# A change to a kernel

A Trainium2 kernel in Tile for eight cores. Each change is traced through the code before it is run; then its result is given, and at the end why.

## The inputs

From the reference program:

~~~python
D_MODEL = 1024
BATCH = 1
SEQ = 512
DEPTH = 2
CHUNK = 64
D_MIX = D_MODEL
D_CONV = D_MIX // 2
D_POOL = D_MIX - D_CONV
CONV_HEADS = 8
CONV_WIDTH = 31
POOL_WINDOWS = (2, 4, 8, 16)
N_POOL_GROUPS = len(POOL_WINDOWS)
POOL_GROUP = D_POOL // N_POOL_GROUPS
D_IN = 2 * D_CONV + D_POOL
PEER_HEADS = 8
N_KEYS = 128
N_EXPERTS = N_KEYS * N_KEYS
D_KEY = 256
D_HALF = D_KEY // 2
PEER_TOPK = 16
PEER_BLOCK = 128
EPS = 1e-6
kernel_name = "hybrid_conv_pool_peer_encoder"
_drawn_inputs = setup_float32
def setup_float32(seed: int = 0) -> dict:
    key = jax.random.key(0)
    ks = jax.random.split(key, 24)
    f32 = jnp.float32
    D = D_MODEL
    def nrm(k, shape, scale):
        return jax.random.normal(k, shape, f32) * scale
    return {
        "x": nrm(ks[0], (BATCH, SEQ, D), 1.0),
        "c": nrm(ks[1], (BATCH, D), 1.0),
        "w_ada": nrm(ks[2], (DEPTH, D, 6 * D), 0.5 * D ** -0.5),
        "b_ada": nrm(ks[3], (DEPTH, 6 * D), 0.02),
        "norm1_g": 1.0 + nrm(ks[4], (DEPTH, D), 0.05),
        "norm2_g": 1.0 + nrm(ks[5], (DEPTH, D), 0.05),
        "w_in": nrm(ks[6], (DEPTH, D, D_IN), D ** -0.5),
        "w_out": nrm(ks[7], (DEPTH, D_MIX, D), D_MIX ** -0.5),
        "conv_w": nrm(ks[8], (DEPTH, CONV_WIDTH, D_CONV), CONV_WIDTH ** -0.5),
        "conv_b": nrm(ks[9], (DEPTH, D_CONV), 0.02),
        "conv_ln_g": 1.0 + nrm(ks[10], (DEPTH, D_CONV), 0.05),
        "conv_ln_b": nrm(ks[11], (DEPTH, D_CONV), 0.02),
        "pool_w": nrm(ks[12], (DEPTH, N_POOL_GROUPS, POOL_GROUP, POOL_GROUP), POOL_GROUP ** -0.5),
        "pool_b": nrm(ks[13], (DEPTH, N_POOL_GROUPS, POOL_GROUP), 0.02),
        "pool_scale": 1.0 + nrm(ks[14], (DEPTH, D_POOL), 0.1),
        "peer_wq": nrm(ks[15], (DEPTH, D, PEER_HEADS * D_KEY), D ** -0.5),
        "peer_keys": nrm(ks[16], (DEPTH, PEER_HEADS, 2, N_KEYS, D_HALF), D_HALF ** -0.5),
        "peer_u": nrm(ks[17], (DEPTH, N_EXPERTS, D), D ** -0.5),
        "peer_v": nrm(ks[18], (DEPTH, N_EXPERTS, D), (PEER_HEADS * PEER_TOPK) ** -0.5),
        "final_g": 1.0 + nrm(ks[19], (D,), 0.05),
    }
def setup_float32(seed=0):
    import zlib
    import numpy as np
    out = dict(_drawn_inputs(seed))
    spreads = {}
    factors = {'norm1_g': 3.355,
     'norm2_g': 8.0,
     'conv_b': 8.0,
     'conv_ln_g': 5.498,
     'conv_ln_b': 8.0,
     'pool_b': 8.0,
     'peer_wq': 2.858,
     'peer_keys': 2.828,
     'peer_u': 3.158,
     'peer_v': 2.842}
    for name, (base, spread) in spreads.items():
        noise = np.random.default_rng([zlib.crc32(name.encode()), seed]).standard_normal(out[name].shape)
        drawn = base * np.exp(spread * noise) if base else spread * noise
        out[name] = __import__('jax').numpy.asarray(drawn.astype(out[name].dtype))
    for name, factor in factors.items():
        out[name] = (out[name] * factor).astype(out[name].dtype)
    return out
def setup_inputs():
    return {k: jnp.asarray(v).astype(jnp.bfloat16) for k, v in setup_float32(0).items()}
~~~

## The kernel

This version passes the check below. Parts that the changes do not touch are left out, as marked.

~~~python
from contextlib import contextmanager
import numpy as np
import concourse.bass as bass
from concourse import mybir
from concourse.kernels.custom_comms.mesh import tile_mesh_allgather_device, tile_mesh_alltoall_device
AF = mybir.ActivationFunctionType
ALU = mybir.AluOpType
AX = mybir.AxisListType
F32 = mybir.dt.float32
BF = mybir.dt.bfloat16
F16 = mybir.dt.float16
U32 = mybir.dt.uint32
I32 = mybir.dt.int32
GROUPS = [list(range(8))]
EPS = 1e-6
LAG = 2
CORES = ("core_a", "core_b", "hbm")
def input_shard_spec():
    return {
        "w_ada": (None, None, CORES),
        "b_ada": (None, CORES),
        "conv_w": (None, None, CORES),
        "conv_b": (None, CORES),
        "pool_w": (None, ("core_a", "core_b"), None, "hbm"),
        "pool_b": (None, ("core_a", "core_b"), "hbm"),
        "pool_scale": (None, CORES),
        "peer_u": (None, CORES, None),
        "peer_v": (None, CORES, None),
    }
def _core_table():
    t = np.zeros((8, 128, 24), np.float32)
    for r in range(8):
        g = r // 2
        w = 2 << g
        t[r, :, 0:4] = [1.0, float(g >= 1), float(g >= 2), float(g >= 3)]
        t[r, :, 4] = 1.0 / w
        t[r, :, 8:24] = 1.0 / np.minimum(np.arange(16) + 1.0, float(w))
    return t.reshape(8 * 128, 24)
def kernel(tc, ins, outs):
    nc = tc.nc
    P = nc.gpsimd
    out = outs[0]
    with tc.sbuf_pool(name="sb", bufs=1) as sb, tc.psum_pool(name="ps", bufs=1) as ps:
        def st(shape, dt, name, tag=None, bufs=None):
            kw = {}
            if tag is not None:
                kw["tag"] = tag
            if bufs is not None:
                kw["bufs"] = bufs
            return sb.tile(shape, dt, name=name, **kw)
        def pt(shape, dt, name, tag, bufs):
            return ps.tile(shape, dt, name=name, tag=tag, bufs=bufs)
        def gather(o, i, pat="R p f -> S p R f"):
            tile_mesh_allgather_device(tc, o, i, pat, replica_groups=GROUPS)
        def a2a(o, i):
            tile_mesh_alltoall_device(tc, o, i, replica_groups=GROUPS)
        def after(a, b):
            info = mybir.DependencyInfo(mybir.DependencyClass.NoSync, mybir.DependencyReason.DATA)
            tc.add_manual_dep(a.ins, b.ins.name, info, reason="order")
        class Ordered:
            def __init__(self):
                self.prev = None
            def _next(self, i):
                if self.prev is not None:
                    after(i, self.prev)
                self.prev = i
                return i
            def matmul(self, *a, **k):
                return self._next(nc.tensor.matmul(*a, **k))
            def transpose(self, *a, **k):
                return self._next(nc.tensor.transpose(*a, **k))
        T = Ordered()
        class Gated:
            def __init__(self, eng):
                self.eng = eng
                self.behind = []
            def __getattr__(self, name):
                f = getattr(self.eng, name)
                def call(*a, **k):
                    i = f(*a, **k)
                    for b in self.behind:
                        after(i, b)
                    return i
                return call
        V, S = Gated(nc.vector), Gated(nc.scalar)
        @contextmanager
        def gate(v, s=None):
            V.behind.append(v)
            if s is not None:
                S.behind.append(s)
            yield
            V.behind.pop()
            if s is not None:
                S.behind.pop()
        def hold(ap):
            w = nc.sync.dma_start(out=seen[0:1, 127:128], in_=ap.bitcast(BF))
            after(w, loads_i[-1])
            loads_i.append(w)
        loads = []
        seen = st([1, 128], BF, "seen")
        def load(dst, src):
            i = nc.sync.dma_start(out=dst, in_=src)
            if loads_i:
                after(i, loads_i[-1])
            if len(loads) >= LAG:
                info = mybir.DependencyInfo(mybir.DependencyClass.Sync, mybir.DependencyReason.DATA)
                tc.add_manual_dep(i.ins, loads[-LAG].ins.name, info, reason="pace")
            loads_i.append(i)
            loads.append(i)
        loads_i = []
        table = nc.inline_tensor(_core_table())
# ... lines 112 to 123 left out
        def load_wada(l):
            wada[l] = []
            n = 2 if l == 0 else 4
            for h in range(n):
                k = 8 // n
                w = st([128, k, 768], BF, f"wada{l}{h}", tag="aw" if l == 0 else "u", bufs=3)
                load(w[:], ins["w_ada"][l, 128 * k * h:128 * k * (h + 1), :].rearrange("(k p) n -> p k n", p=128))
                wada[l] += [w[:, i] for i in range(k)]
# ... lines 132 to 141 left out
        def load_small():
            nc.sync.dma_start(out=coret[:], in_=table[bass.ds(pid * 128, 128), :])
            for h in range(2):
                nc.sync.dma_start(out=rows[R_LG:R_LG + 16, 64 * h:64 * h + 64], in_=ins["conv_ln_g"].rearrange("l (b p) -> (l b) p", p=64))
                nc.sync.dma_start(out=rows[R_LB:R_LB + 16, 64 * h:64 * h + 64], in_=ins["conv_ln_b"].rearrange("l (b p) -> (l b) p", p=64))
            nc.sync.dma_start(out=rows[R_CB:R_CB + 2, 0:64], in_=ins["conv_b"][:, :])
            nc.sync.dma_start(out=rows[R_PB:R_PB + 2, 0:64], in_=ins["pool_b"].rearrange("l g p -> l (g p)"))
            nc.sync.dma_start(out=rows[R_PS:R_PS + 2, 0:64], in_=ins["pool_scale"][:, :])
            nc.sync.dma_start(out=rows[R_N2:R_N2 + 16, :], in_=ins["norm2_g"].rearrange("l (b p) -> (l b) p", p=128))
            nc.sync.dma_start(out=rows[R_FG:R_FG + 8, :], in_=ins["final_g"].rearrange("(b p) -> b p", p=128))
            for h in range(2):
                nc.sync.dma_start(out=cws[1][0:31, 64 * h:64 * h + 64], in_=ins["conv_w"][1])
# ... lines 154 to 173 left out
        P.iota(iotak[:], pattern=[[1, 16], [0, 16]], base=0, channel_multiplier=0, allow_small_or_imprecise_dtypes=True)
        xps = pt([128, 1024], BF, "xps", "pT", 1)
        for b in range(8):
            T.transpose(xps[:, 64 * b:64 * b + 64], xin[:, 128 * b:128 * b + 128], idb[0:64, 0:64])
        xv = xps[:, 0:512].rearrange("p (b t) -> p b t", t=64)
        xs = {}
        for c in range(2):
            xs[0, c] = st([128, 8, 32], F32, f"xT{c}", tag="x", bufs=4)
            V.tensor_copy(out=xs[0, c][:], in_=xv[:, :, 32 * c:32 * c + 32])
        vps = pt([128, 512], BF, "vps", "pG", 1)
        T.transpose(vps[:, 0:64], rowa[:], idb[0:64, 0:64])
        veca = st([128, 64], F32, "veca")
        V.tensor_copy(out=veca[:], in_=vps[:, 0:64])
        vec = st([128, 128], F32, "vec")
        def late_vecs():
            vp2 = pt([128, 512], BF, "vp2", "pG", 1)
            T.transpose(vp2[:, 0:128], rows[:], idb[:])
            V.tensor_copy(out=vec[:], in_=vp2[:, 0:128])
        cth = st([128, 8], F32, "cth")
        S.activation(cth[:], veca[:, R_C:R_C + 8], AF.Tanh, scale=0.5)
        cond = st([128, 8], F32, "cond")
        V.scalar_tensor_tensor(out=cond[:], in0=cth[:], scalar=1.0, in1=veca[:, R_C:R_C + 8], op0=ALU.add, op1=ALU.mult)
        condb = st([128, 8, 2], F16, "condb")
        V.tensor_copy(out=condb[:, :, 0], in_=cond[:])
        V.tensor_tensor(out=condb[:, :, 1], in0=cond[:], in1=condb[:, :, 0], op=ALU.subtract)
        mods = {}
        last = {}
        made = {}
        def make_mod(l):
            mp = pt([128, 512], F32, f"mp{l}", "pX", 2)
            for k in range(8):
                for cb in range(6):
                    last[f"mod{l}"] = T.matmul(mp[:, 2 * cb:2 * cb + 2], lhsT=wada[l][k][:, 128 * cb:128 * cb + 128], rhs=condb[:, k, :], start=(k == 0 and cb == 0), stop=(k == 7 and cb == 5))
                if k == 5:
                    yield
            mpc = st([128, 12], F32, f"mpc{l}")
            V.tensor_copy(out=mpc[:], in_=mp[:, 0:12])
            m6 = st([128, 6], F32, f"m6{l}")
            mv = mpc[:].rearrange("p (a b) -> p a b", b=2)
            V.tensor_tensor(out=m6[:], in0=mv[:, :, 0], in1=mv[:, :, 1], op=ALU.add)
            V.scalar_tensor_tensor(out=m6[:], in0=m6[:], scalar=0.5, in1=veca[:, R_B + 6 * l:R_B + 6 * l + 6], op0=ALU.mult, op1=ALU.add)
            mg = st([128, 8, 6], F32, f"mg{l}")
            made[l] = m6
            yield
            gather(mg[:], m6[:])
            mods[l] = m = st([128, 48], F32, f"mod{l}")
            src = mg[:].rearrange("p a b -> p (a b)")
            V.scalar_tensor_tensor(out=m[:, 8:16], in0=src[:, 8:16], scalar=1.0, in1=veca[:, R_N1 + 8 * l:R_N1 + 8 * l + 8], op0=ALU.add, op1=ALU.mult)
            V.tensor_copy(out=m[:, 0:8], in_=src[:, 0:8])
            yield src
        def finish_mod(l, src):
            m = mods[l]
            V.tensor_copy(out=m[:, 24:32], in_=src[:, 24:32])
            V.tensor_copy(out=m[:, 40:48], in_=src[:, 40:48])
            V.scalar_tensor_tensor(out=m[:, 32:40], in0=src[:, 32:40], scalar=1.0, in1=vec[:, R_N2 + 8 * l:R_N2 + 8 * l + 8], op0=ALU.add, op1=ALU.mult)
            V.tensor_scalar(out=m[:, 16:24], in0=src[:, 16:24], scalar1=0.5, scalar2=None, op0=ALU.mult)
        taps = {}
        def mix_taps(l):
            cps = pt([128, 1024], BF, f"cps{l}", "pT", 1)
            T.transpose(cps[:, 0:32], cws[l][:], idb[0:32, 0:32])
            cwt = st([128, 32], BF, f"cwt{l}", tag="cwt", bufs=2)
            V.tensor_scalar(out=cwt[:], in0=cps[:, 0:32], scalar1=0.5, scalar2=None, op0=ALU.mult)
            dg = st([128, 32, 64], BF, f"dg{l}", tag="dg", bufs=1)
            P.tensor_tensor(out=dg[:], in0=id2[:].unsqueeze(1).broadcast_to([128, 32, 64]), in1=cwt[:].unsqueeze(2).broadcast_to([128, 32, 64]), op=ALU.mult)
            taps[l] = dg
        def load_mix(l):
            w = {}
            w["wi"] = st([128, 8, 256], BF, f"wi{l}", tag="wi", bufs=1)
            src = ins["w_in"][l]
            load(w["wi"][:, :, 0:64], src[:, bass.ds(pid * 64, 64)].rearrange("(k p) n -> p k n", p=128))
            load(w["wi"][:, :, 64:128], src[:, bass.ds(pid * 64 + 512, 64)].rearrange("(k p) n -> p k n", p=128))
            load(w["wi"][:, :, 128:256], src[:, bass.ds((pid // 2) * 128 + 1024, 128)].rearrange("(k p) n -> p k n", p=128))
            w["pw"] = st([128, 64], BF, f"pw{l}", tag="pw", bufs=2)
            nc.sync.dma_start(out=w["pw"][:], in_=ins["pool_w"][l, 0])
            w["dg"] = taps[l]
            return w
        def load_wo(l):
            ts = []
            for q in range(2):
                w = st([128, 4, 1024], BF, f"wo{l}{q}", tag="aw", bufs=3)
                for h in range(2):
                    load(w[64 * h:64 * h + 64], ins["w_out"][l, 512 * h + 256 * q:512 * h + 256 * q + 256, :].rearrange("(r p) n -> p r n", p=64))
                ts.append(w)
            return ts
        def load_wq(l, j):
            w = st([128, 8, 512], BF, f"wq{l}{j}", tag="wv", bufs=4)
            for h in range(2):
                load(w[:, 4 * h:4 * h + 4], ins["peer_wq"][l, 512 * h:512 * h + 512, 512 * j:512 * j + 512].rearrange("(k p) n -> p k n", p=128))
            return w
        def load_v(l, j):
            w = st([128, 16, 256], BF, f"v{l}{j}", tag="wv", bufs=4)
            for h in range(2):
                load(w[:, 8 * h:8 * h + 8], ins["peer_v"][l, 1024 * h:1024 * h + 1024, 256 * j:256 * j + 256].rearrange("(e p) d -> p e d", p=128))
            return w
        uts = {0: [], 1: []}
        us = {0: [], 1: []}
        def load_u(l, j):
            w = st([128, 2, 1024], BF, f"u{l}{j}", tag="u", bufs=3)
            us[l].append(w)
            load(w[:], ins["peer_u"][l, 256 * j:256 * j + 256, :].rearrange("(q p) d -> p q d", p=128))
        def flip_u(l, n):
            for k in range(n):
                e = len(uts[l])
                w = us[l][e // 2]
                tp = pt([128, 1024], BF, f"tp{l}{e}", "pT" if e % 2 == 0 else "pG", 1)
                for b in range(8):
                    T.transpose(tp[:, 128 * b:128 * b + 128], w[:, e % 2, 128 * b:128 * b + 128], idb[:])
                uT = st([128, 8, 128], BF, f"uT{l}{e}", tag="uT", bufs=16)
                eng = V.tensor_copy if l == 1 and e % 3 == 2 else S.copy
                eng(out=uT[:].rearrange("p a b -> p (a b)"), in_=tp[:])
                uts[l].append(uT)
        nwarm = 0
        def warm(n):
            nonlocal nwarm
            nwarm += 1
            d = pt([128, 512], F32, f"warm{nwarm}", "pX", 2)
            for k in range(n):
                T.matmul(d[:], lhsT=idh[:], rhs=iotae[:, 0:32, :], start=True, stop=True)
        def load_keys(l):
            kn = st([128, 16, 128], BF, f"kn{l}", tag="s8", bufs=1)
            load(kn[:], ins["peer_keys"][l].rearrange("h p k d -> k (h p) d"))
            return kn
        def flip_keys(l, kn):
            kt = st([128, 16, 128], BF, f"kt{l}", tag="kt", bufs=1)
            for h in range(2):
                kp = pt([128, 1024], BF, f"kp{l}{h}", "pT" if h == 0 else "pG", 1)
                for j in range(8):
                    T.transpose(kp[:, 128 * j:128 * j + 128], kn[:, 8 * h + j, :], idb[:])
                S.copy(out=kt[:, 8 * h:8 * h + 8, :].rearrange("p a b -> p (a b)"), in_=kp[:])
            kts[l] = kt
        def rsqrt(v, name):
            n, w = v.shape[0], v.shape[1]
            def f(nm, dt=F32):
                return st([n, w], dt, f"{nm}{name}", tag=nm, bufs=1)
            ih, y, vh, t1 = f("rs_i", I32), f("rs_y"), f("rs_h"), f("rs_t")
            V.tensor_scalar(out=ih[:], in0=v.bitcast(I32), scalar1=1, scalar2=None, op0=ALU.logical_shift_right)
            V.tensor_scalar(out=y[:].bitcast(I32), in0=ih[:], scalar1=-1.0, scalar2=float(0x5F376908), op0=ALU.mult, op1=ALU.add)
            V.tensor_scalar(out=vh[:], in0=v, scalar1=-0.5, scalar2=None, op0=ALU.mult)
            for k in (1.50087896, 1.50000057):
                V.tensor_tensor(out=t1[:], in0=y[:], in1=y[:], op=ALU.mult)
                V.tensor_tensor(out=t1[:], in0=t1[:], in1=vh[:], op=ALU.mult)
                V.scalar_tensor_tensor(out=y[:], in0=t1[:], scalar=k, in1=y[:], op0=ALU.add, op1=ALU.mult)
            return y
        def bw(ap, w):
            return ap.unsqueeze(2).broadcast_to([ap.shape[0], ap.shape[1], w])
        def mean_sq(x, name):
            rp = pt([128, 512], F32, f"rp{name}", "pM", 1)
            T.matmul(rp[:, 0:32], lhsT=epsr[:], rhs=one1[:, 0:32], start=True, stop=False)
            sq = st([128, 8, 32], F32, f"sq{name}", tag="m", bufs=10)
            S.activation(sq[:], x, AF.Square)
            rd = st([128, 32], F32, f"rd{name}", tag="rd", bufs=2)
            last["rd"] = V.tensor_reduce(out=rd[:], in_=sq[:].rearrange("p b t -> p t b"), axis=AX.X, op=ALU.add)
            last[name + "r"] = T.matmul(rp[:, 0:32], lhsT=ones[:], rhs=rd[:], start=False, stop=True)
            return rp[:, 0:32]
        def norm_mod(x, a, b, name, rp, send):
            xa = st([128, 8, 32], F32, f"xa{name}", tag="m", bufs=10)
            after(V.tensor_tensor(out=xa[:], in0=x, in1=bw(a, 32), op=ALU.mult), last["rd"])
            r = rsqrt(rp, name)
            t = st([128, 8, 32], F32, f"t{name}", tag="m", bufs=10)
            V.tensor_tensor(out=t[:], in0=xa[:], in1=r[:].unsqueeze(1).broadcast_to([128, 8, 32]), op=ALU.mult)
            pair = st([128, 8, 2, 32], F16, f"pair{name}", tag="pair", bufs=2)
            if send is not None:
                hi = st([128, 8, 32], F16, f"hi{name}", tag="hi", bufs=2)
                V.tensor_tensor(out=hi[:], in0=t[:], in1=bw(b, 32), op=ALU.add)
                send(hi)
                S.copy(out=pair[:, :, 0, :], in_=hi[:])
                V.tensor_tensor(out=t[:], in0=t[:], in1=bw(b, 32), op=ALU.add)
                last["pair"] = V.tensor_tensor(out=pair[:, :, 1, :], in0=t[:], in1=hi[:], op=ALU.subtract)
            else:
                V.tensor_tensor(out=t[:], in0=t[:], in1=bw(b, 32), op=ALU.add)
                V.tensor_copy(out=pair[:, :, 0, :], in_=t[:])
                V.tensor_tensor(out=pair[:, :, 1, :], in0=t[:], in1=pair[:, :, 0, :], op=ALU.subtract)
            return pair
        hgs, yrs, pairs, sps, gts, kts = {}, {}, {}, {}, {}, {}
        def head(l, c, rp=None):
            m = mods[l]
            if rp is None:
                rp = mean_sq(xs[l, c][:], f"a{l}{c}")
            pair = norm_mod(xs[l, c][:], m[:, 8:16], m[:, 0:8], f"a{l}{c}", rp, None)
            hgs[l, c] = hg = st([128, 8, 512], F16, f"hg{l}{c}", tag="r8", bufs=2)
            gather(hg[:], pair[:].rearrange("p a i t -> p (a i t)"))
        def heads(l, rps):
            m = mods[l]
            ps2 = [norm_mod(xs[l, c][:], m[:, 8:16], m[:, 0:8], f"a{l}{c}", rps[c], None) for c in range(2)]
            for c in range(2):
                hgs[l, c] = st([128, 8, 512], F16, f"hg{l}{c}", tag="r8", bufs=2)
            with tc.collective(replica_groups=GROUPS, shared_outs=[hgs[l, 0][:], hgs[l, 1][:]], sems=2) as cc:
                for c in range(2):
                    inc = cc.remote_dma_broadcast_einops(hgs[l, c][:], ps2[c][:].rearrange("p a i t -> p (a i t)"), remote_sem=cc.sems[c], repeat="R p f -> S p R f")
                    cc.wait_inc(cc.sems[c], inc, acquire=[hgs[l, c][:]])
        def zproj(l, c, w, tag):
            hg = hgs[l, c]
            zs = []
            for nm, c0 in (("zc", 0), ("zq", 128)):
                z = pt([128, 512], F32, f"{nm}{l}{c}", tag, 2)
                for i in range(2):
                    for b in range(8):
                        j = T.matmul(z[:, 0:256], lhsT=w["wi"][:, b, c0:c0 + 128], rhs=hg[:, :, 64 * b + 32 * i:64 * b + 32 * i + 32], start=(i == 0 and b == 0), stop=(i == 1 and b == 7))
                zs.append(z[:, 0:256])
            last["z"] = j
            return zs
        hist = {}
        def mix_a(l, c, w, zs):
            zc, zq = zs
            zp = st([128, 272], F32, f"zp{l}{c}", tag="zp", bufs=2)
            up = st([128, 288], F16, f"up{l}{c}", tag="up", bufs=2)
            V.memset(up[:, 286:288], 0.0)
            if c == 0:
                V.memset(zp[:, 0:16], 0.0)
                V.memset(up[:, 0:30], 0.0)
            else:
                hz, hu = hist[l]
                V.tensor_copy(out=zp[:, 0:16], in_=hz[:, 256:272])
# ... lines 387 to 395 left out
            yield
            cv = pt([128, 512], F32, f"cv{l}{c}", "pX", 2)
            for k in range(0, 32, 2):
                last["cv"] = T.matmul(cv[:, 0:257], lhsT=w["dg"][:, k:k + 2, :], rhs=up[:, k:k + 257], start=(k == 0), stop=(k == 30))
# ... lines 400 to 416 left out
            yield
            pp = pt([128, 512], F32, f"pp{l}{c}", "pX", 2)
            for i in range(2):
                last["pp"] = T.matmul(pp[0:64, 0:256], lhsT=w["pw"][:], rhs=ph[:, i], start=(i == 0), stop=(i == 1))
# ... lines 421 to 439 left out
        def mix_b(l, c, wo):
            m = mods[l]
            yr = yrs[l, c]
            yv = yr[:, :, 0, :]
            yf = st([128, 8, 32], F32, f"yf{l}{c}", tag="m", bufs=10)
            def half_mean(src, nm):
                rd = st([128, 16], F32, f"{nm}r{l}{c}", tag="rd2", bufs=2)
                V.tensor_reduce(out=rd[:], in_=src.rearrange("p r t -> p t r"), axis=AX.X, op=ALU.add)
                o = pt([128, 512], F32, f"{nm}{l}{c}", "pM", 1)
                if nm == "va":
                    T.matmul(o[:, 0:16], lhsT=epsr[:], rhs=one1[:, 0:16], start=True, stop=False)
                last["stat"] = T.matmul(o[:, 0:16], lhsT=ones5[:], rhs=rd[:], start=(nm != "va"), stop=True)
                return o[:, 0:16]
            def bt(ap):
                return ap.unsqueeze(1).broadcast_to([128, 8, 16])
            mu = half_mean(yv, "mu")
            yc = st([128, 8, 16], F32, f"yc{l}{c}", tag="m", bufs=10)
            V.tensor_tensor(out=yc[:], in0=yv, in1=bt(mu), op=ALU.subtract)
            sq = st([128, 8, 16], F32, f"ysq{l}{c}", tag="m", bufs=10)
            S.activation(sq[:], yc[:], AF.Square)
            yield
            va = half_mean(sq[:], "va")
            V.tensor_tensor(out=yc[:], in0=yc[:], in1=bw(vec[:, R_LG + 8 * l:R_LG + 8 * l + 8], 16), op=ALU.mult)
            for h in range(2):
                S.copy(out=yf[64:128, :, 16 * h:16 * h + 16], in_=yr[64 * h:64 * h + 64, :, 1, :])
            r = rsqrt(va, f"l{l}{c}")
            V.tensor_tensor(out=yc[:], in0=yc[:], in1=bt(r[:]), op=ALU.mult)
            V.tensor_tensor(out=yc[:], in0=yc[:], in1=bw(vec[:, R_LB + 8 * l:R_LB + 8 * l + 8], 16), op=ALU.add)
            th2 = st([128, 8, 16], F32, f"th2{l}{c}", tag="m", bufs=10)
            S.activation(th2[:], yc[:], AF.Tanh, scale=0.5)
            for h in range(2):
                V.scalar_tensor_tensor(out=yf[0:64, :, 16 * h:16 * h + 16], in0=th2[64 * h:64 * h + 64], scalar=1.0, in1=yc[64 * h:64 * h + 64], op0=ALU.add, op1=ALU.mult)
            yy = st([128, 8, 2, 32], F16, f"yy{l}{c}", tag="pair", bufs=2)
            V.tensor_copy(out=yy[:, :, 0, :], in_=yf[:])
            last["yy"] = V.tensor_tensor(out=yy[:, :, 1, :], in0=yf[:], in1=yy[:, :, 0, :], op=ALU.subtract)
            yield
            mx = pt([128, 512], F32, f"mx{l}{c}", "pX", 2)
            for b in range(8):
                for q in range(8):
                    last["wo"] = T.matmul(mx[:, 64 * b:64 * b + 64], lhsT=wo[q // 4][:, q % 4, 128 * b:128 * b + 128], rhs=yy[:, q], start=(b == 0 and q == 0), stop=(b == 7 and q == 7))
            x1 = st([128, 8, 32], F32, f"x1{l}{c}", tag="x", bufs=4)
            V.tensor_reduce(out=x1[:], in_=mx[:].rearrange("p (b i t) -> p b t i", i=2, t=32), axis=AX.X, op=ALU.add)
            V.tensor_tensor(out=x1[:], in0=x1[:], in1=bw(m[:, 16:24], 32), op=ALU.mult)
            V.tensor_tensor(out=x1[:], in0=x1[:], in1=xs[l, c][:], op=ALU.add)
            xm[l, c] = x1
            yield
        xm = {}
        h2 = {}
        def norm2(l, c):
            m = mods[l]
            rp = mean_sq(xm[l, c][:], f"b{l}{c}")
            h2[l, c] = hg = st([128, 8, 256], F16, f"h2g{l}{c}", tag="r4", bufs=3)
            pairs[l, c] = norm_mod(xm[l, c][:], m[:, 32:40], m[:, 24:32], f"b{l}{c}", rp, lambda hi: gather(hg[:], hi[:].rearrange("p a t -> p (a t)")))
        def query(l, c, wq):
            pair = pairs[l, c]
            kt = kts[l]
            qs = []
            for g in range(2):
                qp = pt([128, 512], F32, f"qp{l}{c}{g}", "pX", 2)
                for j in range(8):
                    k = 8 * g + j
                    for b in range(8):
                        T.matmul(qp[:, 64 * j:64 * j + 64], lhsT=wq[k // 4][:, b, 128 * (k % 4):128 * (k % 4) + 128], rhs=pair[:, b], start=(b == 0), stop=(b == 7))
                qf = st([128, 8, 32], F32, f"qf{l}{c}{g}", tag="m", bufs=10)
                V.tensor_reduce(out=qf[:], in_=qp[:].rearrange("p (j i t) -> p j t i", i=2, t=32), axis=AX.X, op=ALU.add)
                qh = st([128, 8, 32], F16, f"qh{l}{c}{g}", tag="q", bufs=4)
                S.copy(out=qh[:], in_=qf[:])
                ql = st([128, 8, 32], F16, f"ql{l}{c}{g}", tag="q", bufs=4)
                V.tensor_tensor(out=ql[:], in0=qf[:], in1=qh[:], op=ALU.subtract)
                qs.append((qh, ql))
            yield
            sp = pt([128, 4, 128], F32, f"sp{l}{c}", "pS", 1)
            for h in range(8):
                hq, hh = h % 4, h // 4
                for p in range(2):
                    hp = 2 * h + p
                    for i in range(2):
                        last["sp"] = T.matmul(sp[32 * hq:32 * hq + 32, 2 * hh + p, :], lhsT=qs[hp // 8][i][:, hp % 8, :], rhs=kt[:, hp, :], start=(i == 0), stop=(i == 1), tile_position=(0, 32 * hq))
            sps[l, c] = sp
            yield
        pqhs = {}
        def select(l, c):
            sp = sps[l, c]
            tv = st([128, 4, 16], F32, f"tv{l}{c}", tag="tv", bufs=2)
            ti = st([128, 4, 16], U32, f"ti{l}{c}", tag="ti", bufs=2)
            for r in range(4):
                s2 = st([128, 128], F32, f"s2{l}{c}{r}", tag="s2", bufs=2)
                V.max(out=tv[:, r, 0:8], in_=sp[:, r, :])
                V.max_index(out=ti[:, r, 0:8], in_max=tv[:, r, 0:8], in_values=sp[:, r, :])
                V.match_replace(out=s2[:], in_to_replace=tv[:, r, 0:8], in_values=sp[:, r, :], imm_value=-3.0e38)
                V.max(out=tv[:, r, 8:16], in_=s2[:])
                V.max_index(out=ti[:, r, 8:16], in_max=tv[:, r, 8:16], in_values=s2[:])
            tif = st([128, 4, 16], F16, f"tif{l}{c}", tag="tif", bufs=2)
            V.tensor_copy(out=tif[:], in_=ti[:])
            yield
            comb = []
            for h2 in range(2):
                cb = st([128, 16, 16], F32, f"cb{l}{c}{h2}", tag="m", bufs=10)
                V.tensor_tensor(out=cb[:], in0=tv[:, 2 * h2, :].unsqueeze(2).broadcast_to([128, 16, 16]), in1=tv[:, 2 * h2 + 1, :].unsqueeze(1).broadcast_to([128, 16, 16]), op=ALU.add)
                comb.append(cb)
            bv = st([128, 2, 16], F32, f"bv{l}{c}", tag="bv", bufs=2)
            bj = st([128, 2, 16], U32, f"bj{l}{c}", tag="bj", bufs=2)
            for h2 in range(2):
                cf = comb[h2][:].rearrange("q a b -> q (a b)")
                c2 = st([128, 256], F32, f"c2{l}{c}{h2}", tag="c2", bufs=1)
                V.max(out=bv[:, h2, 0:8], in_=cf)
                V.max_index(out=bj[:, h2, 0:8], in_max=bv[:, h2, 0:8], in_values=cf)
                V.match_replace(out=c2[:], in_to_replace=bv[:, h2, 0:8], in_values=cf, imm_value=-3.0e38)
                V.max(out=bv[:, h2, 8:16], in_=c2[:])
                V.max_index(out=bj[:, h2, 8:16], in_max=bv[:, h2, 8:16], in_values=c2[:])
            sm = st([128, 2, 16], F32, f"sm{l}{c}", tag="sm", bufs=2)
            V.tensor_tensor(out=sm[:], in0=bv[:], in1=bv[:, :, 0:1].broadcast_to([128, 2, 16]), op=ALU.subtract)
            S.activation(sm[:], sm[:], AF.Exp)
            yield
            ab = st([128, 2, 2, 16], U32, f"ab{l}{c}", tag="ab", bufs=2)
            V.tensor_scalar(out=ab[:, 0], in0=bj[:], scalar1=4, scalar2=None, op0=ALU.logical_shift_right)
            V.tensor_scalar(out=ab[:, 1], in0=bj[:], scalar1=15, scalar2=None, op0=ALU.bitwise_and)
            abf = st([128, 2, 2, 16], F16, f"abf{l}{c}", tag="abf", bufs=2)
            V.tensor_copy(out=abf[:], in_=ab[:])
            pk = st([128, 3, 2, 16], F32, f"pk{l}{c}", tag="pk", bufs=2)
            for p in range(2):
                e1 = st([128, 2, 16, 16], F16, f"e1{l}{c}{p}", tag="e1", bufs=1)
                for h2 in range(2):
                    V.tensor_tensor(out=e1[:, h2], in0=abf[:, p, h2].unsqueeze(1).broadcast_to([128, 16, 16]), in1=iotak[:], op=ALU.is_equal)
                    V.tensor_tensor(out=e1[:, h2], in0=e1[:, h2], in1=tif[:, 2 * h2 + p, :].unsqueeze(2).broadcast_to([128, 16, 16]), op=ALU.mult)
                    V.tensor_reduce(out=pk[:, p, h2, :], in_=e1[:, h2].rearrange("q a k -> q k a"), axis=AX.X, op=ALU.add)
            ss = st([128, 2], F32, f"ss{l}{c}", tag="ss", bufs=2)
            V.tensor_reduce(out=ss[:], in_=sm[:], axis=AX.X, op=ALU.add)
            V.reciprocal(out=ss[:], in_=ss[:])
            V.tensor_tensor(out=pk[:, 2], in0=sm[:], in1=ss[:].unsqueeze(2).broadcast_to([128, 2, 16]), op=ALU.mult)
            pq = st([128, 3, 32], F32, f"pq{l}{c}", tag="pq", bufs=2)
            V.transpose(pq[:].rearrange("q a b -> q (a b)"), pk[:].rearrange("q a b c -> q (a b c)"))
            pqh = st([128, 3, 32], F16, f"pqh{l}{c}", tag="pqh", bufs=2)
            V.tensor_copy(out=pqh[:], in_=pq[:])
            pqhs[l, c] = pqh
            yield
        def build(l, c, pqh, behind=None):
            gs = st([128, 8, 512], F16, f"gs{l}{c}", tag="s8", bufs=1)
            gv = gs[:].rearrange("p r (i t) -> p (r i) t", t=32)
            ohs = []
            for h in range(2):
                def pb(j):
                    return pqh[:, j, 16 * h:16 * h + 16].unsqueeze(1).broadcast_to([128, 128, 16])
                oh1 = st([128, 128, 16], F16, f"oh1{l}{c}{h}", tag="oh", bufs=3)
                i = V.tensor_tensor(out=oh1[:], in0=iotae[:], in1=pb(0), op=ALU.is_equal)
                if behind is not None and h == 0:
                    after(i, behind)
                V.tensor_tensor(out=oh1[:], in0=oh1[:], in1=pb(2), op=ALU.mult)
                oh2 = st([128, 128, 16], F16, f"oh2{l}{c}{h}", tag="oh", bufs=3)
                V.tensor_tensor(out=oh2[:], in0=iotae[:], in1=pb(1), op=ALU.is_equal)
                for q in range(4):
                    if q % 2 == 0 and h + q > 0:
                        yield
                    gp = pt([128, 4, 128], F32, f"gp{l}{c}{h}{q}", "pG" if q % 2 == 0 else "pT", 1)
                    for t in range(4):
                        T.matmul(gp[:, t, :], lhsT=oh2[:, :, 4 * q + t], rhs=oh1[:, :, 4 * q + t], start=True, stop=True)
                    t0 = 16 * h + 4 * q
                    S.copy(out=gv[:, :, t0:t0 + 4].rearrange("p i t -> p t i"), in_=gp[:])
            g = st([128, 8, 16, 32], F16, f"gr{l}{c}", tag="r8", bufs=2)
            a2a(g[:].rearrange("p r i t -> p r (i t)"), gs[:])
            gts[l, c] = g
            yield
        aw = {}
        def a_tiles(l, c, ps_):
            if (l, c) not in aw:
                aw[l, c] = st([128, 16, 256], F16, f"aw{l}{c}", tag="aw", bufs=3)
            for k in ps_:
                ap = pt([128, 512], F32, f"ap{l}{c}{k}", "pA", 2)
                for i in range(2):
                    for b in range(8):
                        j = T.matmul(ap[:, 256 * i:256 * i + 256], lhsT=uts[l][2 * k + i][:, b, :], rhs=h2[l, c][:, :, 32 * b:32 * b + 32], start=(b == 0), stop=(b == 7))
                S.activation(aw[l, c][:, 2 * k:2 * k + 2].rearrange("p e f -> p (e f)"), ap[:], AF.Gelu)
            return j
        def weigh(l, c):
            g = gts[l, c]
            for k in range(4):
                v = aw[l, c][:, 4 * k:4 * k + 4].rearrange("p e (r t) -> p e r t", t=32)
                i = V.tensor_tensor(out=v, in0=v, in1=g[:, :, 4 * k:4 * k + 4, :].rearrange("p r e t -> p e r t"), op=ALU.mult)
            last["weigh"] = i
        ysd, yrv = {}, {}
        def values(l, c, vt, js, beside=()):
            if (l, c) not in ysd:
                ysd[l, c] = st([128, 2, 8, 128], F16, f"ysd{l}{c}", tag="ysd", bufs=1)
            for j in js:
                yp = pt([128, 512], F32, f"yp{l}{c}{j}", "pA", 2)
                for i in range(2):
                    for e in range(16):
                        T.matmul(yp[:, 256 * i:256 * i + 256], lhsT=vt[j][:, e, 128 * i:128 * i + 128], rhs=aw[l, c][:, e], start=(e == 0), stop=(e == 15))
                    if beside:
                        w = beside.pop(0)
                        if w is not None:
                            next(w)
                S.copy(out=ysd[l, c][:, j // 2, :, 64 * (j % 2):64 * (j % 2) + 64].rearrange("p r (b t) -> p b r t", t=32), in_=yp[:].rearrange("p (b r t) -> p b r t", r=8, t=32))
                if j % 2 == 1:
                    if (l, c) not in yrv:
                        yrv[l, c] = st([128, 2, 8, 128], F16, f"yrv{l}{c}", tag="r4", bufs=3)
                    a2a(yrv[l, c][:, j // 2], ysd[l, c][:, j // 2])
        def settle(l, c, h):
            m = mods[l]
            if h == 0:
                xs[l + 1, c] = st([128, 8, 32], F32, f"x2{l}{c}", tag="x", bufs=4)
            yt = pt([128, 512], F32, f"yt{l}{c}{h}", "pS" if h == 0 else "pM", 1)
            for r in range(8):
                i = T.matmul(yt[:, 0:128], lhsT=idh[:], rhs=yrv[l, c][:, h, r, :], start=(r == 0), stop=(r == 7))
            xc = xs[l + 1, c][:, 4 * h:4 * h + 4, :]
            V.tensor_tensor(out=xc, in0=yt[:, 0:128].rearrange("p (a b) -> p a b", b=32), in1=bw(m[:, 40 + 4 * h:44 + 4 * h], 32), op=ALU.mult)
            V.tensor_tensor(out=xc, in0=xc, in1=xm[l, c][:, 4 * h:4 * h + 4, :], op=ALU.add)
            return i
        def emit(c):
            x = xs[2, c][:]
            rp = mean_sq(x, f"f{c}")
            xa = st([128, 8, 32], F32, f"xf{c}", tag="m", bufs=10)
            V.tensor_tensor(out=xa[:], in0=x, in1=bw(vec[:, R_FG:R_FG + 8], 32), op=ALU.mult)
            r = rsqrt(rp, f"f{c}")
            ob = st([128, 8, 32], BF, f"ob{c}", tag="hi", bufs=2)
            V.tensor_tensor(out=ob[:], in0=xa[:], in1=r[:].unsqueeze(1).broadcast_to([128, 8, 32]), op=ALU.mult)
            op = pt([128, 1024], BF, f"op{c}", "pT", 1)
            for b in range(8):
                g, j = b // 2, b % 2
                T.transpose(op[32 * g:32 * g + 32, 128 * j:128 * j + 128], ob[:, b, :], idb[:], tile_position=(0, 32 * g))
            ot = st([128, 256], BF, f"ot{c}", tag="hi", bufs=2)
            V.tensor_copy(out=ot[:], in_=op[:, 0:256])
            og = st([128, 8, 256], BF, f"og{c}", tag="r4", bufs=3)
            gather(og[:], ot[:])
            for g in range(4):
                dst = out[0].rearrange("(c r t) n -> c t r n", c=2, t=32)[c, :, :, 256 * g:256 * g + 256]
                (nc.sync if g % 2 == 0 else nc.scalar).dma_start(out=dst, in_=og[32 * g:32 * g + 32])
        m0 = make_mod(0)
        next(m0)
        next(m0)
        mg0 = next(m0)
        rp = [mean_sq(xs[0, c][:], f"a0{c}") for c in range(2)]
        mix_taps(0)
        mw = load_mix(0)
        load_small()
        P.iota(iotae[:], pattern=[[1, 128], [0, 16]], base=0, channel_multiplier=0, allow_small_or_imprecise_dtypes=True)
        for j in range(3):
            load_u(0, j)
        with tc.high_priority():
            heads(0, rp)
        hold(hgs[0, 1][0:1, 0, 0:1])
        wo = load_wo(0)
        kn = load_keys(0)
        wq = [load_wq(0, j) for j in range(4)]
        late_vecs()
        finish_mod(0, mg0)
        flip_u(0, 2)
        warm(6)
        zs = {}
        zs[0] = zproj(0, 0, mw, "pA")
        with tc.high_priority():
            a0 = mix_a(0, 0, mw, zs[0])
            next(a0)
            next(a0)
        flip_u(0, 2)
        with tc.high_priority():
            next(a0)
        zs[1] = zproj(0, 1, mw, "pA")
        a1 = mix_a(0, 1, mw, zs[1])
        next(a1)
        b0, b1 = (mix_b(0, c, wo) for c in range(2))
        with tc.high_priority():
            next(b0)
            next(b0)
        with gate(last["yy"]):
            next(a1)
        for j in range(3, 8):
            load_u(0, j)
        with tc.high_priority():
            next(b0)
            warm(4)
            norm2(0, 0)
        next(a1)
        with gate(last["pair"]):
            flip_keys(0, kn)
            flip_u(0, 2)
            next(b1)
            next(b1)
        q = query(0, 0, wq)
        next(q)
        next(b1)
        next(q)
        s0 = select(0, 0)
        next(s0)
        flip_u(0, 2)
        mix_taps(1)
        flip_u(0, 2)
        a_tiles(0, 0, range(1))
        flip_u(0, 2)
        norm2(0, 1)
        next(s0)
        next(s0)
        p0 = pqhs[0, 0]
        a_tiles(0, 0, range(1, 2))
        flip_u(0, 2)
        a_tiles(0, 0, range(2, 4))
        flip_u(0, 2)
        load_wada(1)
        a_tiles(0, 0, range(4, 7))
        m1 = make_mod(1)
        next(m1)
        a_tiles(0, 0, range(7, 8))
        g0 = build(0, 0, p0)
        next(g0)
        q = query(0, 1, wq)
        next(q)
        vt = [load_v(0, j) for j in range(4)]
        for j in range(3):
            load_u(1, j)
        next(g0)
        next(q)
        a_tiles(0, 1, range(0, 1))
        next(g0)
        a_tiles(0, 1, range(1, 2))
        next(g0)
        next(m1)
        with tc.high_priority():
            weigh(0, 0)
        mg1 = next(m1)
        s1 = select(0, 1)
        for k in range(3):
            next(s1)
        p1 = pqhs[0, 1]
        a_tiles(0, 1, range(2, 6))
        finish_mod(1, mg1)
        mw = load_mix(1)
        g1 = build(0, 1, p1, last["weigh"])
        values(0, 0, vt, range(4), [None, g1, g1, g1, g1])
        a_tiles(0, 1, range(6, 7))
        with tc.high_priority():
            settle(0, 0, 0)
        a_tiles(0, 1, range(7, 8))
        with tc.high_priority():
            settle(0, 0, 1)
            rp = mean_sq(xs[1, 0][:], "a10")
            head(1, 0, rp)
        weigh(0, 1)
        wo = load_wo(1)
        kn = load_keys(1)
        values(0, 1, vt, range(0, 1))
        wq = [load_wq(1, 0)]
        flip_u(1, 2)
        load_u(1, 3)
        zs[0] = zproj(1, 0, mw, "pX")
        with tc.high_priority():
            a0 = mix_a(1, 0, mw, zs[0])
            next(a0)
        values(0, 1, vt, range(1, 2))
        wq.append(load_wq(1, 1))
        with tc.high_priority():
            next(a0)
            flip_u(1, 2)
            next(a0)
        load_u(1, 4)
        values(0, 1, vt, range(2, 3))
        wq.append(load_wq(1, 2))
        b0 = mix_b(1, 0, wo)
        with tc.high_priority():
            next(b0)
            next(b0)
        flip_keys(1, kn)
        flip_u(1, 2)
        load_u(1, 5)
        values(0, 1, vt, range(3, 4))
        wq.append(load_wq(1, 3))
        flip_u(1, 2)
        load_u(1, 6)
        load_u(1, 7)
        with tc.high_priority():
            next(b0)
        settle(0, 1, 0)
        with tc.high_priority():
            norm2(1, 0)
            settle(0, 1, 1)
            rp = mean_sq(xs[1, 1][:], "a11")
        flip_u(1, 6)
        head(1, 1, rp)
        q = query(1, 0, wq)
        next(q)
        flip_u(1, 2)
        next(q)
        s0 = select(1, 0)
        next(s0)
        zs[1] = zproj(1, 1, mw, "pX")
        a1 = mix_a(1, 1, mw, zs[1])
        next(a1)
        with gate(last["gl"], last["th"]):
            next(s0)
        a_tiles(1, 0, range(0, 1))
        next(a1)
        with gate(last["ph"]):
            next(s0)
        p0 = pqhs[1, 0]
        a_tiles(1, 0, range(1, 2))
        next(a1)
        b1 = mix_b(1, 1, wo)
        a_tiles(1, 0, range(2, 4))
        next(b1)
        next(b1)
        with gate(last["yy"]):
            g0 = build(1, 0, p0)
        a_tiles(1, 0, range(4, 7))
        next(b1)
        a_tiles(1, 0, range(7, 8))
        norm2(1, 1)
        q = query(1, 1, wq)
        next(q)
        with gate(last["pair"]):
            next(g0)
        next(q)
        a_tiles(1, 1, range(1))
        next(g0)
        a_tiles(1, 1, range(1, 2))
        next(g0)
        a_tiles(1, 1, range(2, 3))
        next(g0)
        vt = [load_v(1, j) for j in range(4)]
        with tc.high_priority():
            weigh(1, 0)
        s1 = select(1, 1)
        for k in range(3):
            next(s1)
        p1 = pqhs[1, 1]
        a_tiles(1, 1, range(3, 8))
        g1 = build(1, 1, p1, last["weigh"])
        values(1, 0, vt, range(4), [g1, g1, g1, g1])
        weigh(1, 1)
        settle(1, 0, 0)
        values(1, 1, vt, range(1))
        settle(1, 0, 1)
        emit(0)
        values(1, 1, vt, range(1, 4))
        settle(1, 1, 0)
        settle(1, 1, 1)
        emit(1)
~~~

## The check

Each version is built for the chip and then run in the instruction-level simulator with its race detector on. The run must end, and the outputs must be finite and agree with the reference within bounds. A version can fail by a data race, a semaphore race, a deadlock, NaN or inf, wrong values, a read of memory that it has not written, or a refusal by the build. The simulator fills memory that was never written with NaN and refuses most reads of bytes that still belong to an earlier tile. Tile gives a tile its slot at its first write; tiles of one tag take their slots in the order in which the code first writes them, while other ready work may be reordered; a deadlock over slots is found when the kernel is built.

## Change 1, to the kernel above

~~~diff
--- before.py
+++ after.py
@@ -233,6 +233,10 @@
             T.transpose(cps[:, 0:32], cws[l][:], idb[0:32, 0:32])
             cwt = st([128, 32], BF, f"cwt{l}", tag="cwt", bufs=2)
             V.tensor_scalar(out=cwt[:], in0=cps[:, 0:32], scalar1=0.5, scalar2=None, op0=ALU.mult)
+            cwts[l] = cwt
+        cwts = {}
+        def mix_band(l):
+            cwt = cwts[l]
             dg = st([128, 32, 64], BF, f"dg{l}", tag="dg", bufs=1)
             P.tensor_tensor(out=dg[:], in0=id2[:].unsqueeze(1).broadcast_to([128, 32, 64]), in1=cwt[:].unsqueeze(2).broadcast_to([128, 32, 64]), op=ALU.mult)
             taps[l] = dg
@@ -316,8 +320,8 @@
             return y
         def bw(ap, w):
             return ap.unsqueeze(2).broadcast_to([ap.shape[0], ap.shape[1], w])
-        def mean_sq(x, name):
-            rp = pt([128, 512], F32, f"rp{name}", "pM", 1)
+        def mean_sq(x, name, tag="pM"):
+            rp = pt([128, 512], F32, f"rp{name}", tag, 1)
             T.matmul(rp[:, 0:32], lhsT=epsr[:], rhs=one1[:, 0:32], start=True, stop=False)
             sq = st([128, 8, 32], F32, f"sq{name}", tag="m", bufs=10)
             S.activation(sq[:], x, AF.Square)
@@ -627,8 +631,8 @@
                         T.matmul(yp[:, 256 * i:256 * i + 256], lhsT=vt[j][:, e, 128 * i:128 * i + 128], rhs=aw[l, c][:, e], start=(e == 0), stop=(e == 15))
                     if beside:
                         w = beside.pop(0)
-                        if w is not None:
-                            next(w)
+                        for f in w:
+                            f() if callable(f) else next(f)
                 S.copy(out=ysd[l, c][:, j // 2, :, 64 * (j % 2):64 * (j % 2) + 64].rearrange("p r (b t) -> p b r t", t=32), in_=yp[:].rearrange("p (b r t) -> p b r t", r=8, t=32))
                 if j % 2 == 1:
                     if (l, c) not in yrv:
@@ -670,8 +674,10 @@
         mg0 = next(m0)
         rp = [mean_sq(xs[0, c][:], f"a0{c}") for c in range(2)]
         mix_taps(0)
+        mix_band(0)
         mw = load_mix(0)
         load_small()
+        mix_taps(1)
         P.iota(iotae[:], pattern=[[1, 128], [0, 16]], base=0, channel_multiplier=0, allow_small_or_imprecise_dtypes=True)
         for j in range(3):
             load_u(0, j)
@@ -684,7 +690,7 @@
         late_vecs()
         finish_mod(0, mg0)
         flip_u(0, 2)
-        warm(6)
+        warm(9)
         zs = {}
         zs[0] = zproj(0, 0, mw, "pA")
         with tc.high_priority():
@@ -705,11 +711,12 @@
             next(a1)
         for j in range(3, 8):
             load_u(0, j)
+        warm(4)
         with tc.high_priority():
             next(b0)
-            warm(4)
+        next(a1)
+        with tc.high_priority():
             norm2(0, 0)
-        next(a1)
         with gate(last["pair"]):
             flip_keys(0, kn)
             flip_u(0, 2)
@@ -721,12 +728,11 @@
         next(q)
         s0 = select(0, 0)
         next(s0)
-        flip_u(0, 2)
-        mix_taps(1)
-        flip_u(0, 2)
+        flip_u(0, 4)
         a_tiles(0, 0, range(1))
         flip_u(0, 2)
         norm2(0, 1)
+        mix_band(1)
         next(s0)
         next(s0)
         p0 = pqhs[0, 0]
@@ -764,60 +770,56 @@
         finish_mod(1, mg1)
         mw = load_mix(1)
         g1 = build(0, 1, p1, last["weigh"])
-        values(0, 0, vt, range(4), [None, g1, g1, g1, g1])
-        a_tiles(0, 1, range(6, 7))
+        values(0, 0, vt, range(4), [[], [g1], [g1], [g1], [g1]])
+        a_tiles(0, 1, range(6, 8))
         with tc.high_priority():
             settle(0, 0, 0)
-        a_tiles(0, 1, range(7, 8))
-        with tc.high_priority():
-            settle(0, 0, 1)
-            rp = mean_sq(xs[1, 0][:], "a10")
-            head(1, 0, rp)
         weigh(0, 1)
         wo = load_wo(1)
         kn = load_keys(1)
-        values(0, 1, vt, range(0, 1))
-        wq = [load_wq(1, 0)]
-        flip_u(1, 2)
         load_u(1, 3)
-        zs[0] = zproj(1, 0, mw, "pX")
-        with tc.high_priority():
-            a0 = mix_a(1, 0, mw, zs[0])
-            next(a0)
-        values(0, 1, vt, range(1, 2))
-        wq.append(load_wq(1, 1))
-        with tc.high_priority():
-            next(a0)
-            flip_u(1, 2)
-            next(a0)
         load_u(1, 4)
-        values(0, 1, vt, range(2, 3))
-        wq.append(load_wq(1, 2))
+        wq = []
+        def own(f, *a):
+            def g():
+                with tc.high_priority():
+                    f(*a)
+            return g
+        def flips(n):
+            return lambda: flip_u(1, n)
         b0 = mix_b(1, 0, wo)
-        with tc.high_priority():
-            next(b0)
-            next(b0)
+        rps = {}
+        def z10():
+            zs[0] = zproj(1, 0, mw, "pX")
+            mx[0] = mix_a(1, 0, mw, zs[0])
+            next(mx[0])
+        def stat(c):
+            rps[c] = mean_sq(xs[1, c][:], f"a1{c}", "pM" if c == 0 else "pS")
+        mx = {}
+        values(0, 1, vt, range(4), [
+            [own(settle, 0, 0, 1), flips(1)],
+            [own(stat, 0), own(lambda: head(1, 0, rps[0])), lambda: wq.append(load_wq(1, 0)), flips(1)],
+            [flips(1)],
+            [flips(1), lambda: wq.append(load_wq(1, 1)), lambda: load_u(1, 5), own(z10)],
+            [own(lambda: next(mx[0])), flips(1)],
+            [own(lambda: next(mx[0])), flips(1), lambda: wq.append(load_wq(1, 2)), lambda: load_u(1, 6)],
+            [own(next, b0), flips(1)],
+            [lambda: wq.append(load_wq(1, 3)), lambda: load_u(1, 7), own(settle, 0, 1, 0), own(next, b0)],
+        ])
         flip_keys(1, kn)
         flip_u(1, 2)
-        load_u(1, 5)
-        values(0, 1, vt, range(3, 4))
-        wq.append(load_wq(1, 3))
+        with tc.high_priority():
+            settle(0, 1, 1)
+            stat(1)
+            next(b0)
+            norm2(1, 0)
+        head(1, 1, rps[1])
         flip_u(1, 2)
-        load_u(1, 6)
-        load_u(1, 7)
-        with tc.high_priority():
-            next(b0)
-        settle(0, 1, 0)
-        with tc.high_priority():
-            norm2(1, 0)
-            settle(0, 1, 1)
-            rp = mean_sq(xs[1, 1][:], "a11")
-        flip_u(1, 6)
-        head(1, 1, rp)
         q = query(1, 0, wq)
         next(q)
         flip_u(1, 2)
         next(q)
+        flip_u(1, 3)
         s0 = select(1, 0)
         next(s0)
         zs[1] = zproj(1, 1, mw, "pX")
@@ -862,7 +864,7 @@
         p1 = pqhs[1, 1]
         a_tiles(1, 1, range(3, 8))
         g1 = build(1, 1, p1, last["weigh"])
-        values(1, 0, vt, range(4), [g1, g1, g1, g1])
+        values(1, 0, vt, range(4), [[g1], [g1], [g1], [g1]])
         weigh(1, 1)
         settle(1, 0, 0)
         values(1, 1, vt, range(1))
~~~

### Trace

1. Hunks in order.
- `mix_taps` is split: it keeps `cps` (pT) and `cwt` (bufs=2); the new `mix_band` writes `dg` (bufs=1) and sets `taps[l]`.
- `mean_sq` takes a PSUM tag, pM or pS, each bufs=1.
- `values` runs a list of callables or generators after each `i` group.
- `mix_taps(1)` moves up behind `load_small()`; `warm(6)` becomes `warm(9)` (pX).
- `warm(4)` moves ahead of `next(b0)`, and `next(a1)` moves ahead of `norm2(0, 0)` (pX).
- `mix_band(1)` goes behind `norm2(0, 1)`.
- The layer boundary is folded into `values(0, 1, ...)`: tags wv (4), u (3), aw (3), uT (16), pA, pX, pS, pM, pT, pG, r4, r8, x, s8, and the paced load chain.
- The `values(1, 0, ...)` call gets lists.

2. Names and operands. `cwts` is bound before the first `mix_taps` call. Generators are not callable, so `g1` goes to `next(f)`. `own(next, b0)` calls `next(b0)`. The outer `mx = {}` exists before `z10` runs, and `mx` in `mix_b` is local. `mix_band(0)` precedes `load_mix(0)` and `mix_band(1)` precedes `load_mix(1)`. `mix_band` on GpSimd reads `id2` and `cwt`, both SBUF. `mix_taps(1)` reads `cws[1]` after `load_small` writes `cws[1][0:31, ...]`. Row 31 and the conv tail of `mix_a` are in lines left out.

3. Counts. Layer 0 flips: 2+2+2+4+2+2+2 = 16. Layer 1: seven `flips(1)`, then 2+2+2+3, total 16, all before `a_tiles(1, 0, range(0, 1))`. `b0` gets three `next` calls for three yields, and `mx[0]` gets three. Is each `us[1][e // 2]` present when flipped? Flips 0 to 3 use u0 and u1, flips 4 and 5 use u2, flip 6 uses u3, flips 7 and 8 use u3 and u4, and all eight tiles are listed by step 7 of `beside`. No index runs short.

4. Positions. `values(0, 1)` runs eight groups, (j, i) = (0,0) to (3,1), and `beside` entry n follows group n. `T` chains all TensorE work in code order. `vt[j]` is last read by group (j, 1), that is group 2j+1. `wq(1,0)` is at entry 1, `wq(1,1)` at 3, `wq(1,2)` at 5, `wq(1,3)` at 7. Each wv write follows the last reader of the matching `vt`, so the four wv slots come free in time.

5. The u tag and the load chain. The sync queue order is wo(1,0), wo(1,1), kn1, u3, u4, wq0, wq1, u5, wq2, u6, wq3, u7. With bufs=3:
- u3 needs u0, freed by flips 0 and 1 (entries 0 and 1).
- u4 needs u1, freed by flips 2 and 3 (entries 2 and 3).
- u5 needs u2, freed by flips 4 and 5 (entries 4 and 5).
- u6 needs u3, freed by flips 6 and 7; flip 7 is in `flip_u(1, 2)` after `flip_keys`.
- u7 needs u4, freed by flips 8 and 9; flip 9 follows `head(1, 1)`.

Does a TensorE instruction earlier than a freeing flip need a load queued behind the blocked one? wq0 sits behind u4, wq2 behind u5 and wq3 behind u6. Their first reader is `query(1, 0)`, after flip 10. u5 is first read at flip 10, u6 at flip 12 and u7 at flip 14. Each is later than the flip that frees its slot, so the chain has no cycle here.

6. The aw tag, bufs=3. Before `load_wo(1)` the order is wada00, wada01, wo00, wo01, aw(0,0), aw(0,1), wo10, wo11. wo00 is freed by the third `next(b1)`. wo10 and wo11 take the slots of wo01 and aw(0,0), whose last reader is `values(0, 0)`. `kn1` (s8) waits for the `a2a` of `gs(0,1)`, done inside `values(0, 0)`. None of these waits on layer 1 work.

7. uT, bufs=16. Flip 0 needs a layer 0 slot. `a_tiles(0, 1, range(6, 8))` now stands before `values(0, 1)`, so all sixteen are released earlier in the `T` chain.

8. pM and pS, one slot each.
- Entry 0: `yt001` (pM), read by its own `V.tensor_tensor`.
- Entry 1: `rpa10` (pM), read in `rsqrt` of `head(1, 0)`.
- Entry 6: `mu` (pM), read by the subtract before the yield.
- Entry 7: `yt010` (pS), then `va` (pM), read in the same segment.
- After: `yt011` (pM), `rpa11` (pS), `rpb10` (pM) in `norm2(1, 0)`.

`rpa11` stays live until `head(1, 1)`. Is another pS tile written meanwhile? The next is `sp` in the second `next(q)`, after `head(1, 1, rps[1])`. The `"pS"` argument keeps it clear of `rpb10`. `yt010` reads `yrv[0, 1][:, 0]`, written by the `a2a` after j = 1. `yt011` reads half 1, written after j = 3, and comes after `values` returns. pS tiles are [128, 512] F32, 2 KiB, equal to `sp`.

9. The `after(..., last["rd"])` edge. In `head(1, 1)` the last `rd` belongs to `norm2(1, 0)`, an earlier instruction, so the edge points backward. The `rd` tag has two slots and each tile is read by its own matmul at once.

10. pX, bufs=2, layer 0. `warm(4)` now comes with `cv01` in one slot. Its readers come in the third segment of `a1`, and the other slot held `pp00`, read in the third segment of `a0`. A warm tile has no reader and frees after its matmuls. Then `mx00` and `pp01` follow, and `mx00` is reduced in its own segment. In layer 1, zc, zq, cv, pp, mx keep their relative order, with `yp` on pA between them. An open `yp` group is complete per half before each entry, and the entries write other banks. pA alternates `yp0` to `yp3`, each copied after its second entry.

11. `dg` and `cwt`. `dg1` waits for the `cv01` matmuls, long before `mix_band(1)`. In code order, on GpSimd, it follows the gather of `norm2(0, 1)`. `cwt0` and `cwt1` fill both slots. `cps1` takes pT after `cps0` is read. Its transpose now precedes `flip_u(0, 2)` and waits for the `cws[1]` DMA. `heads(0, rp)` has no TensorE instruction, and `load_small` is traced before `hold`.

12. Remaining SBUF tags. r4 (3): at entry 3, h2g01 is released, yrv00 was last read in entry 0, and yrv01 is live. h2g10 then finds a free slot. r8 (2): hg10 needs gr00, freed by `weigh(0, 0)`; hg11 needs gr01, freed by `weigh(0, 1)`. x (4): x2(0,1) at entry 7 takes the slot of xm00, last read at entry 0. x1(1,0) takes that of xm01, last read by `settle(0, 1, 1)`, now traced before the third `next(b0)`. pair (2): yy10 is read by `mx` before `pair` b10 and a11 are both live. `kt1` waits only for `query(0, 1)`. No tag grows in size.

13. Weighing. No slot wait points forward, no read precedes its writer and the counts match. The riskiest new access is `rpa11` on pS across `norm2(1, 0)`, closed by `head(1, 1, rps[1])` standing before the `sp` matmuls. The next is u6 and u7 in the load chain, closed by flips 7 and 9 preceding `query(1, 0, wq)`. The residual risk is a deadlock through sync queue order. The forecast is a pass.

Verdict before the run: it passes the check (chance of passing: 77 in 100).

### Result

The version passed the check.

## Why change 1 passed

A near version deadlocked:

~~~text
concourse.bass_interp.DeadlockException: Deadlock detected!
Tile u17_2665 (needed by I-2666, InstDMACopy from kernel.py::102) is waiting for a slot of tag 'u' of pool 'sb' (bufs=3); all of that tag's slots are held by u14_2274, u15_2440, u16_2606.
Tile rpb10_2846 (needed by I-2847, InstMatmult from kernel.py::69) is waiting for a slot of tag 'pM' of pool 'ps' (bufs=1); all of that tag's slots are held by rpa11_2770.
If the tiles on a line above must be live at the same time, raise bufs= for their tag or give some of them another tag.
Core 0, ins I-2852, InstMatmult from kernel.py::69 deadlocked waiting for instruction I-2847, InstMatmult from kernel.py::69 to start in instruction I-2852
[cut]
~~~

From that version to this one:

~~~diff
--- before.py
+++ after.py
@@ -321,6 +321,6 @@
         def bw(ap, w):
             return ap.unsqueeze(2).broadcast_to([ap.shape[0], ap.shape[1], w])
-        def mean_sq(x, name):
-            rp = pt([128, 512], F32, f"rp{name}", "pM", 1)
+        def mean_sq(x, name, tag="pM"):
+            rp = pt([128, 512], F32, f"rp{name}", tag, 1)
             T.matmul(rp[:, 0:32], lhsT=epsr[:], rhs=one1[:, 0:32], start=True, stop=False)
             sq = st([128, 8, 32], F32, f"sq{name}", tag="m", bufs=10)
@@ -675,8 +675,8 @@
         rp = [mean_sq(xs[0, c][:], f"a0{c}") for c in range(2)]
         mix_taps(0)
-        mix_taps(1)
         mix_band(0)
         mw = load_mix(0)
         load_small()
+        mix_taps(1)
         P.iota(iotae[:], pattern=[[1, 128], [0, 16]], base=0, channel_multiplier=0, allow_small_or_imprecise_dtypes=True)
         for j in range(3):
@@ -795,5 +795,5 @@
             next(mx[0])
         def stat(c):
-            rps[c] = mean_sq(xs[1, c][:], f"a1{c}")
+            rps[c] = mean_sq(xs[1, c][:], f"a1{c}", "pM" if c == 0 else "pS")
         mx = {}
         values(0, 1, vt, range(4), [
~~~

The weak point is `rpa11`, written by `stat(1)` and kept live across `norm2(1, 0)` until `head(1, 1, rps[1])` reads it. The line `"pM" if c == 0 else "pS"`, through the new `tag` argument of `mean_sq`, keeps it off the one `pM` slot. The diff also moves `mix_taps(1)` behind `load_small()`, which writes `cws[1]`; the printed message names no tile of that call.

The rule comes from the check's description: tiles of one tag are first written in code order, and a write waits for a free slot.

In the near version `rpb10_2846` waited for `pM`, held by `rpa11_2770`. The readers of `rpa11` write the `rs_i` and `rs_h` tiles of `rsqrt` (bufs=1). Those follow the tiles of `norm2(1, 0)`, which need `rpb10`. The message does not name this edge, so it is the likely closing of the cycle. I-2852 is likely the second matmul of `rpb10`, chained behind I-2847 by `T`.

The `u17_2665` line follows from it: `u14_2274` is freed by flips 8 and 9, and flip 9 stands behind I-2847 in `T`. A slot deadlock is found at build, so no program results.

The original kernel traced `norm2(1, 0)` before `mean_sq(xs[1, 1][:], "a11")`, so `pM` sufficed. On `pS`, `yt010` is read inside its own `settle`, and the next tile, `sp`, comes after `head(1, 1, rps[1])`.

On a chip. No chip run of this version is shown, and a pass in the simulator leaves that open.

The trace in hindsight. Step 8 decided it, without naming the `rsqrt` tags that likely close the cycle.

Step 12 is false on tag x: "x2(0,1) at entry 7 takes the slot of xm00" and "x1(1,0) takes that of xm01". The order is `xT0`, `xT1`, xm00, xm01, x2(0,0), x2(0,1), x1(1,0). With four slots the sixth tile needs only `xT1` freed and the seventh xm00, last read at entry 0. Step 12 is also early on tag r4: yrv01 is not live at entry 3, since the `a2a` that first writes it is traced just after that entry.

Left-out lines carried the readers of `cv01` and `pp00` (step 10) and the third yield of `mx[0]` (step 3). The engine of the gather (step 11) was a guess. The pass settles, for the check, the load-chain doubt and the uncounted tag m.

To carry over. When a reorder leaves a tile of a one-slot tag live across another call, list every tile of that tag written before its last reader. Then check whether that reader writes a one-slot scratch tag whose earlier tile depends on the newcomer.
